# A change to a kernel

A Trainium2 kernel in Tile. Each change is traced through the code before it is run; then its result is given, and at the end why.

## The inputs

From the reference program:

~~~python
D_MODEL = 1024
BATCH = 1
SEQ = 1024
DEPTH = 2
DEC_BATCH = 8
DEC_SEQ = 8
PAST_LEN = 1024
PAGE_SIZE = 128
N_META = 16
CONV_WIDTH = 4
CHUNK = 64
BLOCK = 128
FRONT_PAD = BLOCK - N_META
DN_HEADS = 4
DN_DK = 128
DN_DV = 128
DN_QK = DN_HEADS * DN_DK
DN_V = DN_HEADS * DN_DV
DN_CONV = 2 * DN_QK + DN_V
SSM_HEADS = 4
SSM_HEADDIM = 64
SSM_GROUPS = 2
SSM_STATE = 128
SSM_INNER = SSM_HEADS * SSM_HEADDIM
SSM_BC = SSM_GROUPS * SSM_STATE
SSM_CONV = SSM_INNER + 2 * SSM_BC
SWA_Q_HEADS = 4
SWA_KV_HEADS = 2
SWA_HEAD_DIM = 64
SWA_Q = SWA_Q_HEADS * SWA_HEAD_DIM
SWA_KV = SWA_KV_HEADS * SWA_HEAD_DIM
WINDOW = 128
ROPE_THETA = 10000.0
D_MIX = DN_V + SSM_INNER + SWA_Q
D_FF = -(-8 * D_MODEL // (3 * 256)) * 256
IN_WIDTHS = (DN_CONV, DN_V, DN_HEADS, DN_HEADS, SSM_CONV, SSM_INNER, SSM_HEADS, SWA_Q, SWA_KV, SWA_KV)
D_IN = sum(IN_WIDTHS)
kernel_name = "hymba_style_deltanet_ssd_swa_decoder_step"
~~~

The reference program's inputs, by name, type and shape:

~~~text
x_prompt: float32 [1, 1024, 1024]
x_sample: float32 [8, 8, 1024]
state_dn: float32 [2, 8, 4, 128, 128]
state_dn_conv: float32 [2, 8, 3, 1536]
state_ssm: float32 [2, 8, 4, 64, 128]
state_ssm_conv: float32 [2, 8, 3, 768]
cache_swa_k: float32 [2, 8, 128, 2, 64]
cache_swa_v: float32 [2, 8, 128, 2, 64]
meta_tokens: float32 [16, 1024]
w_in: float32 [2, 1024, 3596]
dn_conv_w: float32 [2, 4, 1536]
dn_a_log: float32 [2, 4]
dn_dt_bias: float32 [2, 4]
dn_norm_w: float32 [2, 128]
ssm_conv_w: float32 [2, 4, 768]
ssm_conv_b: float32 [2, 768]
ssm_a_log: float32 [2, 4]
ssm_dt_bias: float32 [2, 4]
ssm_d: float32 [2, 4]
ssm_norm_w: float32 [2, 256]
swa_sinks: float32 [2, 4]
w_out: float32 [2, 1024, 1024]
g_pre_mix: float32 [2, 1024]
g_post_mix: float32 [2, 1024]
g_pre_ffn: float32 [2, 1024]
g_post_ffn: float32 [2, 1024]
w_ffn_in: float32 [2, 1024, 5632]
w_ffn_out: float32 [2, 2816, 1024]
~~~

## The kernel

This version passes the check below. Parts that the changes do not touch are left out, as marked.

~~~python
from contextlib import ExitStack
import numpy as np
import concourse.bass as bass
import concourse.tile as tile
from concourse import mybir
F32 = mybir.dt.float32
F16 = mybir.dt.float16
I32 = mybir.dt.int32
AF = mybir.ActivationFunctionType
ALU = mybir.AluOpType
AX = mybir.AxisListType
PSUM = bass.MemoryType.PSUM
DRAM = bass.MemoryType.DRAM
DEPTH = 2
NT = 9
NTOK = 1104
D = 1024
NF = 22
WS = 128.0
XS = 4.0
DS = 1.0 / (WS * XS)
GROUPS = ((0, 384), (384, 384), (768, 336))
RW = 1131
HT = NTOK // 2
CH = ((0, 256), (256, 296))
HB = ((0, 512), (1696, 1184))
HS = 0.5 * DS * DS * XS
# ... lines 28 to 33 stand in the diff
    f = np.float32
    ar = np.arange
    j = ar(128)
    seg = np.concatenate([ar(64) // 8, np.full(16, 8)])
# ... lines 38 to 67 left out
    inv = (10000.0 ** (-ar(32) / 32.0)).astype(f)
# ... lines 69 to 93 left out
NG = 23
NOW = -1.0
class Plan:
# ... lines 97 to 99 left out
        self.clk = dict.fromkeys("TVSGD", 0.0)
        self.wr = {}
        self.done = {}
        self.banks, self.start, self.acc = {}, {}, {}
        self.tasks = []
        self.last = 0.0
    @staticmethod
    def box(a):
        row, pn = a.ap[0]
        lo = a.offset % row if row else a.offset
        p0 = a.offset // row if row else 0
        hi = lo + 1 + sum((n - 1) * s for s, n in list(a.ap)[1:])
# ... lines 112 to 189 left out
    def mark(self, *keys):
        for key in keys:
            self.done[key] = self.last
    def add(self, prio, gen):
        self.tasks.append([prio, 0.0, None, gen])
        self.tasks.sort(key=lambda x: x[0])
    def run(self, *until):
        done = self.done
# ... lines 198 to 238 left out
def build(tc, A, depth=DEPTH):
    nc = tc.nc
    P = Plan()
    V, S, G, T, DQ = (P.engine(e, k) for e, k in ((nc.vector, "V"), (nc.scalar, "S"), (nc.gpsimd, "G"),
                                                 (nc.tensor, "T"), (nc.sync, "D")))
    dma = DQ.dma_start
    mark, done = P.mark, P.done
    es = ExitStack()
    def pool(name, bufs=1, space=None, stack=es, **k):
        if space is not None:
            k["space"] = space
        if stack is not es:
            k["reuse_waits"] = "tile"
        return stack.enter_context(tc.tile_pool(name=name, bufs=bufs, **k))
    def act(out, in_, func=AF.Copy, **k):
        S.activation(out=out, in_=in_, func=func, **k)
    def stt(out, a, s, b, op0, op1):
        V.scalar_tensor_tensor(out, a, s, b, op0=op0, op1=op1)
    def tt(out, a, b, op):
        n = 1
        for x in out.shape[1:]:
            n *= x
        t = {k: max(P.clk[k], P.clk["T"]) + P.RATE[k][0] * n for k in "VG"}
        (V if t["V"] <= t["G"] else G).tensor_tensor(out, a, b, op=op)
# ... lines 263 to 267 left out
    MUL, ADD, SUB, MAX = ALU.mult, ALU.add, ALU.subtract, ALU.max
# ... lines 269 to 271 left out
    wp = pool("w", 3)
    xnp = pool("xn")
    sm = pool("small", 2)
    abp = pool("ab", 2)
    bigp = pool("big", NG)
    psd = pool("psd", 2, PSUM)
    psm = pool("psm", 1, PSUM)
    drp = pool("dram", 1, DRAM)
# ... lines 280 to 287 left out
    MHALF, HALF = (cpool.tile([128, NT], F32, name=n) for n in ("mhalf", "half"))
    G.memset(MHALF, -0.5)
    G.memset(HALF, 0.5)
    ident, U, U8, ONES, OB8, SEGM = (K32(n) for n in ("ident", "u", "u8", "ones", "ob8", "segm"))
# ... lines 292 to 298 stand in the diff
        t = psm.tile([128, 512], F32, tag=tag, bufs=n, name="ps_" + tag)
        P.take(tag, n, t)
        return t
    def v4(p):
        return p.rearrange("p (a c) -> p a c", a=4)
    alt = [0]
    def pd(wide=False):
        if wide:
            alt[0] += 1
            k = alt[0] // 2 % 3
            if k:
                return PS("o" if k == 1 else "inv")
        return psd.tile([128, 512], F32, tag="d", name="pd")
    live = [0]
    def room(n):
        return lambda: live[0] + n <= NG
    def hold(n=1):
        live[0] += n
        assert live[0] <= NG, live[0]
    def free(n=1):
        live[0] -= n
    def big(shape, dt, name):
        return bigp.tile(shape, dt, tag="g", name=name)
    def later(key, fn, n=0):
        def g():
            yield (key,)
            fn()
# ... lines 326 to 332 stand in the diff
    def want(key, src, n, where):
        queue.append((key, src, n, where))
    took, split = [0], [0]
    seven = [False]
    def load7(my, key, src):
        r = []
        seven[0] = True
        for z in range(2):
            yield lambda: wfree["raw"] > 0
            wfree["raw"] -= 1
            r.append(rawp.tile([128, 1024], F32, tag="raw", name="raw"))
# ... lines 344 to 347 left out
        for k in range(4):
            yield lambda: split[0] == my and ("ffn", key[1]) in done and wfree["w2"] + wfree["w"] > 0
            where = "w2" if wfree["w2"] else "w"
            wfree[where] -= 1
            w = (w2p[0] if where == "w2" else wp).tile([128, 2, 1024], F16, tag=where, name="wsp")
# ... lines 353 to 360 left out
            elif k == 1:
# ... lines 362 to 365 left out
                tt(c, c, a, SUB)
            elif k == 2:
                yield from put(0, b)
                yield from put(1, d)
                wfree["raw"] += 1
            else:
                yield from put(0, c)
                wfree["raw"] += 1
                split[0] += 1
# ... lines 375 to 380 stand in the diff
            if wfree["raw"] == 0 or took[0] == len(queue) or seven[0]:
                continue
            my = took[0]
            took[0] += 1
            key, src, n, where = queue[my]
            if where == "s":
                yield from load7(my, key, src)
                continue
# ... lines 389 to 407 stand in the diff
                hold()
# ... lines 409 to 419 stand in the diff
    def drop(key):
        w, where = slab.pop(key)
        if where == "g":
            free()
        else:
            wfree[where] += 1
    def first_load(s):
        key = ("wA", 0, s)
        hold(2)
        raw = big([128, 1024], F32, "raw")
# ... lines 430 to 434 left out
        slab[key] = (w, "g")
# ... lines 436 to 441 left out
    def rsqrt(x, C, n, mul, add, tag):
        y = sm.tile([128, n], F32, tag="rq_y" + tag, name="rqy")[:C]
        G.tensor_scalar(y, x, mul, add, op0=MUL, op1=ADD)
        yield None
        power(y, y, -0.5)
        yield None
        return y
    def squares(x, C, i, dst, ss, halves=False):
# ... lines 450 to 459 left out
    def norm_t(xt, C, i, gb, dst, xs, tag, halves=False):
        ss = sm.tile([128, 1], F32, tag="ss" + tag, name="ss")
        squares(xt, C, i, dst, ss, halves)
        yield None
        r = yield from rsqrt(ss[:C], C, 1, 1.0 / (D * XS * XS), EPS / (XS * XS), tag)
        stt(xs[:C], xt[:C], r, gb[:C], MUL, MUL)
        yield None
        for hf in range(2):
            yield "tr" if hf == 0 else "ch"
            p = v4(PS("tr" if hf == 0 else "ch"))
            for a in range(4):
                T.transpose(p[:, a, :C], xs[:C, (hf * 4 + a) * 128:(hf * 4 + a + 1) * 128], ident[:C, :C])
            hi, lo = (dst[:, hf * 4:hf * 4 + 4, z] for z in range(2))
            pc = p[:, :, :C]
            if halves and i == 8:
                hi, lo = (t.rearrange("p k (s c) -> p k s c", s=2)[:, :, :, 512:] for t in (hi, lo))
                pc = pc.rearrange("p k (s c) -> p k s c", s=2)
            else:
                o = at2(i) if halves else i * 128
                hi, lo = (t[:, :, o:o + C] for t in (hi, lo))
            act(hi, pc)
            V.tensor_tensor(lo, pc, hi, op=SUB)
            yield NOW if hf == 0 else None
    def post_norm(C, gb, xt, m, i, dst, halves=False):
        ss = sm.tile([128, 1], F32, tag="ss2", name="ss2")
        squares(m, C, i, dst, ss, halves)
        yield None
        tt(m[:C], m[:C], gb[:C], MUL)
        r = yield from rsqrt(ss[:C], C, 1, 1.0 / D, EPS, "p")
        stt(xt[:C], m[:C], r, xt[:C], MUL, ADD)
        yield None
# ... lines 491 to 494 left out
    def mm3x(out, xh, xl, wh, wl, first, last):
        T.matmul(out, lhsT=xh, rhs=wh, start=first, stop=False)
        T.matmul(out, lhsT=xh, rhs=wl, start=False, stop=False)
        T.matmul(out, lhsT=xl, rhs=wh, start=False, stop=last)
    def dense_ws(p, w, xn, g):
        g0, gn = g
        for kt in range(8):
# ... lines 502 to 505 left out
    def dense_tok(p, X, ws, i, n, kts=range(8)):
        C = tsz(i)
        for kt in kts:
# ... lines 509 to 512 left out
            xh, xl = X(kt, 0, i * 128, C), X(kt, 1, i * 128, C)
# ... lines 514 to 529 left out
    def put_mixed(mx, c0, n, ps, p0=0, pn=128, view=None):
        hi = mx[p0:p0 + pn, 0, c0:c0 + n]
        lo = mx[p0:p0 + pn, 1, c0:c0 + n]
        if view is not None:
            hi, lo = view(hi), view(lo)
        act(hi, ps, scale=XS)
        stt(lo, ps, XS, hi, MUL, SUB)
    def seqv(a):
        return a.rearrange("p (b s) -> p b s", b=8)
    class Layer:
        pass
    LY = [Layer() for _ in range(depth + 1)]
    for l, L in enumerate(LY[:depth]):
# ... lines 543 to 549 stand in the diff
        for s in range(0 if l else 4, 4):
            want(("wA", l, s), A["wtA"][l, s].rearrange("p a b -> p (a b)"), 1024, "g")
        for s in range(4):
            want(("wB", l, s), A["wtB"][l, s].rearrange("p a b -> p (a b)"), 536, ("xn", l, 6))
        for ci in list(range(16, 22)) + [h * 4 + t for h in range(4) for t in (1, 0, 2, 3)]:
            want(("wf", l, ci), A["wf"][l, ci].rearrange("p a b -> p (a b)"), 1024, "w")
        for s in range(8):
            want(("wo", l, s), A["wo"][l, s].rearrange("p a b -> p (a b)"), 1024, ("proj", l) if s > 2 else "w")
        for c in range(NF):
            src = [A["wfi"][l, 2 * c + z].rearrange("p a b -> p (a b)") for z in range(2)]
            if c < NPL:
                for z in range(2):
# ... lines 562 to 588 stand in the diff
        hold()
        tm = big([128, 2, 512], F32, "tm")
        xv = L.xn2.rearrange("p (b k) z (s c) -> s b p k z c", b=2, s=2)
        def put(d, f):
            act(d[:, :, 0], f)
            tt(d[:, :, 1], f, d[:, :, 0], SUB)
        def part(x, q):
            return x[:, :, :, q * 128:min(q * 128 + 128, HT)]
# ... lines 597 to 599 left out
        for q in it:
            f, g = temps(q)
            a11, a12, a21, a22 = (part(xv[s, b], q) for s in range(2) for b in range(2))
# ... lines 603 to 620 left out
        for q in own:
            f, g = temps(q)
            a11, a21 = part(xv[0, 0], q), part(xv[1, 0], q)
# ... lines 624 to 632 left out
    def dense():
        for L in LY[:depth]:
# ... lines 635 to 678 left out
            for h in range(4):
# ... lines 680 to 683 left out
                key = ("wf", l, h * 4 + 3)
# ... lines 685 to 704 left out
            for hf in range(2):
                yield tuple(wo[hf * 4:hf * 4 + 4])
                for i in part:
# ... lines 708 to 711 left out
                    for q in range(2):
                        a = abp.tile([128, 256], F32, tag="a", name="mo")
                        act(a[:C], p[:C, q * 256:q * 256 + 256], scale=DS)
                        key = ("mo", l, i, hf, q)
# ... lines 716 to 722 left out
            L.xn2 = xnp.tile([128, 8, 2, NTOK], F16, tag="xn", name="xn")
            mark(("gains", l))
            for i in range(NT):
# ... lines 726 to 734 left out
                xt = big([128, D], F32, "xt")
# ... lines 736 to 738 left out
                for hf in range(2):
                    p = pd()
                    ws = wo[hf * 4:hf * 4 + 4]
# ... lines 742 to 745 left out
                    else:
                        yield from dense_tok(p, mx, ws, i, 512)
                        act(ms, p[:C], scale=DS)
# ... lines 749 to 751 left out
                P.add(1, out_post(L, i, m, xt))
            for k in wo:
                drop(k)
            free(8)
            P.add(0, when([("xn2", l, i) for i in range(NT)], lambda: free(2)))
# ... lines 757 to 766 stand in the diff
                    pgu = []
                    for gu in range(2):
                        p = pd(True)[:, :gn]
                        pgu.append(p)
                        for kt in range(8):
                            o = gu * 512 + kt % 4 * 128
                            w = slab[wk[kt // 4]][0]
                            mm3(p, w[:, 0, o:o + 128], w[:, 1, o:o + 128], L.xn2[:, kt, 0, g0:g0 + gn],
                                L.xn2[:, kt, 1, g0:g0 + gn], kt == 0, kt == 7)
                            yield NOW
# ... lines 777 to 786 stand in the diff
                        drop(w)
                    mark(("hid", l, c))
                if c == NPL - 1:
                    mark(("plain", l, k))
            yield room(1)
            hold()
            U = big([128, 2, HT], F32, "U")
            xv = L.xn2.rearrange("p (b k) z (s c) -> s b p k z c", b=2, s=2)
# ... lines 795 to 804 stand in the diff
                    w = slab[("wi", l, c, sl)][0][:, o]
                    p = [PS(t) if t != "d" else psd.tile([128, 512], F32, tag="d", name="pd") for t in
                         (("d", "d"), ("inv", "inv"), ("o", "o"), ("tr", "ch"))[turn % 4]]
                    turn += 1
                    for kt in range(4):
                        wh, wl = (w[:, z * 512 + kt * 128:z * 512 + kt * 128 + 128] for z in range(2))
                        x = ops[n][:, kt]
                        for z in range(2):
                            for q, (c0, cn) in zip(p, CH):
                                T.matmul(q[:, :cn], lhsT=wh, rhs=x[:, z, c0:c0 + cn], start=kt + z == 0, stop=False)
                        for q, (c0, cn) in zip(p, CH):
                            T.matmul(q[:, :cn], lhsT=wl, rhs=x[:, 0, c0:c0 + cn], start=False, stop=kt == 3)
                        if kt < 3:
                            yield NOW
                    if o or sl == 3:
# ... lines 820 to 826 stand in the diff
                        elif n == 2:
                            V.tensor_tensor(b1, q, ua, op=ADD)
                            a = abp.tile([128, 384], F32, tag="a", name="a")[:, :cn]
                            act(a, b1, AF.Tanh, scale=DS * 0.5)
                            stt(b1, a, 1.0, b1, ADD, MUL)
# ... lines 832 to 893 stand in the diff
        for i in it:
            C = tsz(i)
            yield room(1)
            hold()
            xt = big([128, D], F32, "xt")
            dma(xt[:C], A["x"][i * 128:i * 128 + C, :])
            yield None
            yield (("gb0",),)
            yield from norm_t(xt, C, i, L.gb0, L.xn, xt, "n")
# ... lines 903 to 907 left out
        V.tensor_reduce(nm, s, axis=AX.X, op=MAX)
        V.tensor_tensor(nm, nm, sink, op=MAX)
        es_ = sm.tile([128, 4], F32, tag="es" + tag, name="es")[:C, :H]
        V.tensor_tensor(es_, sink, nm, op=SUB)
# ... lines 912 to 918 left out
        V.tensor_tensor(dn, dn, es_, op=ADD)
# ... lines 920 to 1061 left out
        o1 = swp.tile([128, 2, 128], F32, name="o1")
# ... lines 1063 to 1067 left out
        V.tensor_tensor(o2, o2, rd.unsqueeze(2).to_broadcast([128, 2, 64]), op=MUL)
# ... lines 1069 to 1078 left out
        q7, q8 = L.qkv[3][:, 1, :], L.qkv[4][:, 0, :]
# ... lines 1080 to 1101 left out
        act(e12, e12, AF.Exp, scale=-1.0)
# ... lines 1103 to 1106 left out
        V.tensor_tensor(s12, s12, e12, op=MUL)
        V.tensor_tensor(q12, s12, s12, op=MUL)
# ... lines 1109 to 1117 left out
        L.dt = s12[:, :, 8:12]
# ... lines 1119 to 1131 left out
        L.gc, L.E, L.gl, L.gls = gc, E, gl, gls
# ... lines 1133 to 1154 left out
        V.tensor_tensor(dec, gt, gc, op=SUB)
# ... lines 1156 to 1169 left out
        key = ("wf", l, ci)
# ... lines 1171 to 1225 left out
        act(lt, lt, AF.Exp, scale=-1.0)
        mk = U[:, None, :] if C == 128 else U8[:80, None, :]
        G.tensor_tensor(lt, lt, mk.to_broadcast([C, n, C]), op=MUL)
    QUADS = ((0, 1, 2, 3), (4, 5, 6, 7), (8,))
# ... lines 1230 to 1232 left out
    def dn_x(L, h, nm):
        def then(u, tmp):
            l, H = L.l, L.HS[h]
            X = H[nm] = {"u": u, "c": compact(u, L.gp.tile([128, 80], F32, tag="c" + nm, bufs=3, name="c" + nm))}
# ... lines 1237 to 1241 left out
            a = L.gp.tile([128, NT], F32, tag="ss" + nm, bufs=3, name="ss" + nm)
# ... lines 1243 to 1260 left out
            b2, d2 = (L.gp.tile([128, NT], F32, tag=n, bufs=3, name=n) for n in ("b2", "d2"))
# ... lines 1262 to 1294 left out
            G.tensor_tensor(M, M, H["b2"][:C, b[0]:b[0] + n].unsqueeze(2).to_broadcast([C, n, C]), op=MUL)
# ... lines 1296 to 1374 left out
    def dn_prep(L):
        l, gc = L.l, L.gc
        for h in range(4):
            H = L.HS[h]
            for b in PAIRS:
# ... lines 1380 to 1383 left out
                X = big([128, 4, 2, 128], F32, "prep")
# ... lines 1385 to 1516 left out
    def dn_gate(L, h, qd, b, og):
        l, dnp, H = L.l, L.dnp, L.HS[h]
        C, n = tsz(b[0]), len(b)
        yield (("og", l, h, qd), ("sz", l, h))
        if qd == 0:
            L.mixed[h] = big([128, 2, NTOK], F16, "mixed")
        sso = sm.tile([128, 4], F32, tag="sso", name="sso")
        src = og
# ... lines 1525 to 1531 stand in the diff
        vts(eq[:C, :n], H["ssq"][:C, b[0]:b[0] + n], EPS, EPS * 128 * 128, ADD, MUL)
        yield None
        V.tensor_tensor(sso[:C, :n], sso[:C, :n], eq[:C, :n], op=ADD)
        f = yield from rsqrt(sso[:C, :n], C, n, 1.0 / 128, 0.0, "o")
        for k0 in range(0, n, 2):
            m = min(2, n - k0)
            on = dnp.tile([128, 2, 128], F32, tag="on", bufs=2, name="on")
            V.tensor_tensor(on[:C, :m], src[:C, k0:k0 + m], f[:, k0:k0 + m].unsqueeze(2).to_broadcast([C, m, 128]),
# ... lines 1540 to 1547 left out
            c0 = (b[0] + k0) * 128
            g_ = dnp.tile([128, 2, 128], F32, tag="on", bufs=2, name="g_")[:, :m, :C]
            szv = H["sz"][:, c0:c0 + m * C].rearrange("p (a c) -> p a c", a=m)
            V.tensor_tensor(g_, p[:, :m, :C], szv, op=MUL)
            hi, lo = (L.mixed[h][:, z, c0:c0 + m * C].rearrange("p (a c) -> p a c", a=m) for z in range(2))
# ... lines 1553 to 1565 left out
        def r2(tag, bufs=1):
# ... lines 1567 to 1610 left out
    def ssm_seq(L):
# ... lines 1612 to 1621 left out
        for i in range(NT):
# ... lines 1623 to 1679 left out
            if i == 8:
                mark(("hT", l))
                later(("hT", l), lambda: dma(A["ssm_p"][l], h2))
                for g in range(2):
# ... lines 1684 to 1706 left out
                    later(("hs", l, g), lambda g=g: dma(A["ssm_s"][l, g], hs[g]), 1)
                    yield None
                free()
            yield None
        yield (("ssm", l, 7), ("ssm", l, 8))
        free(6)
        mark(("ssmend", l))
    def ssm_gate(L, i, y, nwy):
        l, C = L.l, tsz(i)
# ... lines 1716 to 1722 stand in the diff
        r = yield from rsqrt(ss[:C], C, 2, 1.0 / 128, EPS, "y")
        yg = y[:C].rearrange("p (g r) d -> p g (r d)", g=2)
        V.tensor_tensor(yg, yg, r.unsqueeze(2).to_broadcast([C, 2, 128]), op=MUL)
        yield None
        if i == 0:
            for g in range(2):
                L.mixed[4 + g] = big([128, 2, NTOK], F16, "mixed")
# ... lines 1730 to 1733 left out
        for g in range(2):
            hi, lo = (L.mixed[4 + g][:, z, i * 128:i * 128 + C] for z in range(2))
            act(hi, pt_[:, g * 128:g * 128 + C], scale=nwy[:, g:g + 1])
            stt(lo, pt_[:, g * 128:g * 128 + C], nwy[:, g:g + 1], hi, MUL, SUB)
        mark(("ssm", l, i))
        yield None
    def out_post(L, i, m, xt):
        l, C = L.l, tsz(i)
        yield (("out", l, i), ("gains", l))
        yield from post_norm(C, L.gpo, xt, m, i, L.xn2, True)
        dma(xd[2 * l][i * 128:i * 128 + C, :], xt[:C])
        yield from norm_t(xt, C, i, L.gpf, L.xn2, m, "x", True)
# ... lines 1746 to 1781 stand in the diff
        for n, shp in (("cw", [128, 18, 5]), ("vec", [128, 28]), ("nw", [128, 3])):
            t = lpool.tile(shp, F32, tag="lp_" + n, name="lp_" + n)
            dma(t, A[n][l])
            setattr(L, n, t)
        yield room(2)
        hold(2)
        L.csw = []
        for n in ("csa", "csb"):
            L.csw.append(big([128, A[n].shape[1]], F32, n))
# ... lines 1791 to 1797 left out
        act(L.cw, L.cw, scale=0.5)
        L.nwd = sm.tile([128, 1], F32, tag="nwd", name="nwd")
# ... lines 1800 to 1804 left out
    L = LY[0]
    L.xn = xnp.tile([128, 8, 2, NTOK], F16, tag="xn", name="xn")
    hold()
    for L in LY[:depth]:
        order_loads(L)
    L = LY[0]
    it = iter(range(NT))
    L.gb0 = big([128, D], F32, "gb0")
# ... lines 1813 to 1829 left out
    for L in LY[:depth]:
        l = L.l
        mx_st = ExitStack()
        L.gp = pool("gp", 1, stack=mx_st)
        L.coll = L.gp.tile([128, 18, 27], F32, tag="coll", bufs=1, name="coll")
        mark(("gp", l))
        sub = ExitStack()
        L.swp = pool("swa", 1, stack=sub)
# ... lines 1838 to 1842 left out
        sub = ExitStack()
        L.ssp = pool("ssm", 1, stack=sub)
        it = iter(range(NT))
# ... lines 1846 to 1850 left out
        sub = ExitStack()
        L.dnp = pool("dn", 2, stack=sub)
        it = iter([(h, b) for h in range(4) for b in QUADS])
# ... lines 1854 to 1860 left out
        dma(A["cso"][l], L.coll)
        sub.close()
        mx_st.close()
        sub = ExitStack()
        w2p[0] = pool("w2", 3, stack=sub)
        wfree["w2"] = 3
        sst = ExitStack()
        L.stp = pool("st", 1, stack=sst)
        L.st = L.stp.tile([128, 3, 4, 2, HT], F16, name="st")
# ... lines 1870 to 1888 stand in the diff
OUTS = {
    "y": (NTOK, D), "dn_p": (DEPTH, 4, 128, 128), "dn_s": (DEPTH, 4, 128, 8, 128),
    "cso": (DEPTH, 128, 18, 27), "ssm_p": (DEPTH, 128, 256), "ssm_s": (DEPTH, 2, 128, 8, 128),
    "k_p": (DEPTH, 128, 128), "v_p": (DEPTH, 128, 128), "k_s": (DEPTH, 8, 128, 128), "v_s": (DEPTH, 8, 128, 128),
}
def prep(inp):
    a = {k: np.asarray(v) for k, v in inp.items()}
    f = np.float32
    L = a["w_in"].shape[0]
    c = np.ascontiguousarray
    o = {}
    o["x"] = np.concatenate([a["meta_tokens"], a["x_prompt"][0, :1008], a["x_sample"].reshape(64, D),
                             a["x_prompt"][0, 1008:]], 0)
    w = a["w_in"].reshape(L, 8, 128, -1)
    o["wf"] = c(np.stack([w[..., s:s + 128].transpose(0, 2, 1, 3) for s in IN_TILES], 1))
    wq = w[..., 3084:3340].reshape(L, 8, 128, 2, 2, 64).swapaxes(3, 4).reshape(L, 8, 128, 256)
    o["wtA"] = c(np.concatenate([wq, w[..., 3340:3596]], -1).reshape(L, 4, 2, 128, 512).transpose(0, 1, 3, 2, 4))
    wb = np.concatenate([w[..., 2824:3080], w[..., 2048:2056], w[..., 3080:3084]], -1)
    o["wtB"] = c(wb.reshape(L, 4, 2, 128, 268).transpose(0, 1, 3, 2, 4))
    wo = a["w_out"].reshape(L, 4, 2, 128, 2, 512)
# ... lines 1909 to 1915 stand in the diff
    cwt = np.concatenate([cwt, cb], 1)
    o["cw"] = c(cwt.reshape(L, 5, 18, 128).transpose(0, 3, 2, 1))
    vec = np.concatenate([np.zeros((L, 4), f), a["dn_dt_bias"], a["ssm_dt_bias"], a["dn_a_log"], a["ssm_a_log"],
                          a["ssm_d"], a["swa_sinks"]], 1)
    o["vec"] = c(np.broadcast_to(vec[:, None], (L, 128, 28)))
    o["snk"] = c(np.broadcast_to(a["swa_sinks"][:, None, :, None], (L, 4, 4, 8)).reshape(L, 128, 1))
    o["nw"] = c(np.stack([a["dn_norm_w"], a["ssm_norm_w"][:, :128], a["ssm_norm_w"][:, 128:]], 2))
    st = np.concatenate([a["state_dn_conv"], a["state_ssm_conv"]], 3)
    o["cst"] = c(st.reshape(L, 8, 3, 18, 128).transpose(0, 3, 4, 1, 2))
# ... lines 1925 to 1931 left out
def post(r, L=DEPTH):
# ... lines 1933 to 1941 left out
    return tuple(c(t) for t in (
        yp, ys, r["dn_p"][:, None], cp[..., :1536], sp, cp[..., 1536:],
        r["k_p"].reshape(L, 1, 128, 2, 64), r["v_p"].reshape(L, 1, 128, 2, 64),
        r["dn_s"].transpose(0, 3, 1, 2, 4), cS[..., :1536], sS, cS[..., 1536:],
        r["k_s"].reshape(L, 8, 128, 2, 64), r["v_s"].reshape(L, 8, 128, 2, 64)))
def make(arrays, depth=DEPTH):
    import concourse.bacc as bacc
    nc = bacc.Bacc("TRN2", target_bir_lowering=False, num_devices=1)
    A = {n: nc.dram_tensor(n, a.shape, mybir.dt.from_np(a.dtype), kind="ExternalInput").ap()
         for n, a in arrays.items()}
    for n, s in OUTS.items():
        A[n] = nc.dram_tensor(n, s, F32, kind="ExternalOutput").ap()
# ... lines 1954 to 1962 left out
~~~

## The check

Each version is built for the chip and then run in the instruction-level simulator with its race detector on. The run must end, and the outputs must be finite and agree with the reference within bounds. A version can fail by a data race, a semaphore race, a deadlock, NaN or inf, wrong values, a read of memory that it has not written, or a refusal by the build. The simulator fills memory that was never written with NaN and refuses most reads of bytes that still belong to an earlier tile. Tile gives a tile its slot at its first write; tiles of one tag take their slots in the order in which the code first writes them, while other ready work may be reordered; a deadlock over slots is found when the kernel is built.

## Change 1, to the kernel above

~~~diff
--- before.py
+++ after.py
@@ -28,6 +28,9 @@
 NPL = 3
 NPT = 3
 EPS = 1e-6
+FSEQ = (1, 2, 5, 6, 3, 7, 4)
+FW = {1: (0, 0), 2: (1, 0), 5: (0, 1), 6: (1, 1), 3: (1, 1), 7: (0, 0), 4: (1, 0)}
+FT = ((0, 2, 1, 3), (4, 6, 5, 7))
 def tsz(i):
     return 128 if i < 8 else 80
 def const_arrays():
@@ -292,7 +295,6 @@
     id16 = K16("ident")
     zd = drp.tile([depth, NTOK, 256], F32, name="zd")
     od = drp.tile([depth, NT, 128, D], F32, name="od")
-    md = drp.tile([depth, NT, 128, 768], F32, name="md")
     xd = [drp.tile([NTOK, D], F32, name=f"xd{i}") for i in range(2 * depth)]
     def PS(tag):
         n = {"tr": 1, "inv": 2, "ch": 1, "o": 2}[tag]
@@ -326,7 +328,7 @@
             free(n)
             mark((key, "st"))
         P.add(0, g())
-    wfree = {"w": 3, "w2": 0, "f": 0, "raw": 2}
+    wfree = {"w": 3, "w2": 0, "raw": 2}
     w2p = [None]
     slab = {}
     queue = []
@@ -375,6 +377,16 @@
             slab[key + (k,)] = (w, where)
             mark(key + (k,))
             yield NOW
+    def tchain(l, s):
+        return LY[l].tcx[:, s * 2048:s * 2048 + (2048 if s < 5 else 1024)].bitcast(F32)
+    def winograd_t(key, raw):
+        t = tchain(*key[1::2])
+        n = key[2]
+        if n < 7 and n > 4:
+            V.tensor_tensor(t, raw, t, op=SUB)
+            return t
+        V.tensor_tensor(raw, *((t, raw) if n == 7 else (raw, t)), op=SUB)
+        return raw
     def loader():
         while True:
             yield lambda: wfree["raw"] > 0 and took[0] < len(queue) and not seven[0]
@@ -389,19 +401,28 @@
             wfree["raw"] -= 1
             raw = rawp.tile([128, 1024], F32, tag="raw", name="raw")[:, :n]
             dma(raw, src)
+            if where == "t" and key[2] == 5:
+                yield (("tc", key[1]),)
+                dma(tchain(*key[1::2]), A["wfo"][key[1], 0, 0, :, 2 * key[3]:2 * key[3] + n // 512, :]
+                    .rearrange("p a b -> p (a b)"))
             yield None
             def avail():
                 if split[0] != my:
                     return False
+                if where == "t":
+                    return ("ffn", key[1]) in done and (
+                        wfree["w2"] > 0 if key[2] != 4 or key[3] == 5 else live[0] < NG)
                 if where == "f":
-                    return ("ffn", key[1]) in done and wfree["w2"] + wfree["w"] + wfree["f"] > 0
+                    return ("ffn", key[1]) in done and wfree["w2"] + wfree["w"] > 0
                 if where == "w":
                     return wfree["w"] > 0
                 return live[0] < NG and (where == "g" or where in done)
             yield avail
             yield P.clk["V"]
             if where == "f":
-                where = "w2" if wfree["w2"] else "w" if wfree["w"] else "f"
+                where = "w2" if wfree["w2"] else "w"
+            elif where == "t":
+                where = "g" if key[2] == 4 and key[3] < 5 else "w2"
             elif where != "w":
                 where = "g"
             if where == "g":
@@ -409,11 +430,16 @@
             else:
                 wfree[where] -= 1
             split[0] += 1
-            pl, tag = {"g": (bigp, "g"), "f": (bigp, "g"), "w": (wp, "w"), "w2": (w2p[0], "w2")}[where]
+            pl, tag = {"g": (bigp, "g"), "w": (wp, "w"), "w2": (w2p[0], "w2")}[where]
+            x = raw
+            if key[0] == "w2" and key[2] not in (1, 2, 3):
+                x = winograd_t(key, raw)
             w = pl.tile([128, 2, n], F16, tag=tag, name="wsp")
-            act(w[:, 0, :n], raw, scale=WS)
-            stt(w[:, 1, :n], raw, WS, w[:, 0, :n], MUL, SUB)
+            act(w[:, 0, :n], x, scale=WS)
+            stt(w[:, 1, :n], x, WS, w[:, 0, :n], MUL, SUB)
             wfree["raw"] += 1
+            if key[0] == "w2" and key[2:] == (4, 5):
+                mark(("tcend", key[1]))
             slab[key] = (w, where)
             mark(key)
             yield NOW
@@ -543,7 +569,7 @@
         L.l, L.first, L.last = l, l == 0, l == depth - 1
         L.mixed, L.qkv, L.sw, L.kT, L.qT, L.sx, L.SS = {}, [], {}, {}, {}, {}, {}
         L.HS = [{"D": {}, "X": {}} for _ in range(4)]
-        L.hid = []
+        L.hp, L.S2 = [], {}
         L.KSW = lambda n, L=L: L.csw[OSW[n][0]][:, OSW[n][1]:OSW[n][1] + OSW[n][2]]
     def order_loads(L):
         l = L.l
@@ -562,27 +588,71 @@
                     want(("wi", l, c, z), src[z], 1024, "f")
             else:
                 want(("wi", l, c), src, 1024, "s")
-        for qd in range(4):
-            for s in range(6):
-                k = 4 if s < 5 else 2
-                want(("w2", l, qd, s), A["wfo"][l, qd, :, 4 * s:4 * s + k, :].rearrange("p a b -> p (a b)"),
-                     k * 256, "f")
+        items = [(n, s) for n in FSEQ[:5] for s in range(6)]
+        items += [x for s in range(7) for x in ((7, s), (4, s - 1)) if 0 <= x[1] < 6]
+        for n, s in items:
+            r, c = FW[n]
+            k = 2 if s < 5 else 1
+            want(("w2", l, n, s), A["wfo"][l, r, c, :, 2 * s:2 * s + k, :].rearrange("p a b -> p (a b)"),
+                 k * 512, "t")
     def load_g(l, k, t):
         dma(t, A["gains"][l, k:k + 1, :].partition_broadcast(128))
         return t
-    def put_hid(L, c, h, k, a, tail):
-        if tail:
-            d = L.hid[c][:, 1024:1184].rearrange("p (z s c) -> p z s c", z=2, s=2)[:, :, h]
-            a = a[:, 256:]
-        else:
-            o = HB[h][k]
-            d = L.hid[c][:, o:o + 512].rearrange("p (z c) -> p z c", z=2)
-            a = a[:, :256]
-        act(d[:, 0], a)
-        tt(d[:, 1], a, d[:, 0], SUB)
-    def hid_at(L, c, z, i):
-        o = 1024 + z * 80 if i == 8 else HB[i % 2][i // 4] + z * 256 + i // 2 % 2 * 128
-        return L.hid[c][:, o:o + tsz(i)]
+    def hid_out(L, c, h, k):
+        (x, y), o = L.hp[c // 2], c % 2 * HT
+        if k == 0:
+            return [(x[:, o + h * 256:o + h * 256 + 256], 0, 256)]
+        if h == 0:
+            return [(y[:, o:o + 296], 0, 296)]
+        return [(y[:, o + 296:o + HT], 0, 256), (x[:, o + 512:o + HT], 256, 40)]
+    def hid_new(L):
+        L.hp.append(tuple(big([128, RW], F32, "hid") for _ in range(2)))
+    def quarters(L, k):
+        x, y = L.hp[k]
+        for j in range(2):
+            yield x[:, j * HT:j * HT + 512].rearrange("p (h c) -> p h c", h=2)
+        for j in range(2):
+            v = y[:, j * HT:j * HT + HT]
+            yield bass.AP(v.tensor, v.offset, [list(v.ap[0]), [296, 2], [1, 256]])
+    def hid_sums(L):
+        l = L.l
+        yield (("wi", l, NF - 1, 3),)
+        for n in FSEQ:
+            for q in range(6):
+                ks = range(2 * q, min(2 * q + 2, NF // 2))
+                yield tuple(("hid", l, c) for k in ks for c in (2 * k, 2 * k + 1))
+                yield lambda: wfree["w"] > 0
+                wfree["w"] -= 1
+                w = L.S2[n, q] = wp.tile([128, 2, 2, 512], F16, tag="w", name="hsp")
+                for k in ks:
+                    yield P.clk["V"]
+                    a11, a12, a21, a22 = quarters(L, k)
+                    if n == 5:
+                        V.tensor_tensor(a21, a21, a22, op=ADD)
+                    elif n == 6:
+                        V.tensor_tensor(a21, a21, a11, op=SUB)
+                    elif n == 3:
+                        V.tensor_tensor(a12, a12, a21, op=SUB)
+                    elif n == 7:
+                        V.tensor_tensor(a21, a22, a21, op=SUB)
+                    x = {1: a11, 2: a12, 5: a21, 6: a21, 3: a12, 7: a21, 4: a22}[n]
+                    hi, lo = (w[:, k % 2, z].rearrange("p (h c) -> p h c", h=2) for z in range(2))
+                    act(hi, x)
+                    V.tensor_tensor(lo, x, hi, op=SUB)
+                    if n in (3, 4):
+                        free()
+                mark(("S2", l, n, q))
+    def hid_tails(L):
+        l = L.l
+        yield (("tc", l),)
+        for k in range(NF // 2):
+            for h, (x, o) in enumerate(zip(L.hp[k][::-1], (256, 512))):
+                x = x[:, :2 * HT].rearrange("p (j c) -> p j c", j=2)[:, :, o:o + 40]
+                hi, lo = (L.tl[:, k, :, z, h * 40:h * 40 + 40] for z in range(2))
+                act(hi, x)
+                V.tensor_tensor(lo, x, hi, op=SUB)
+            mark(("tl", l, k))
+            yield None
     def combos(L, it, own):
         l = L.l
         yield room(1)
@@ -757,10 +827,10 @@
             yield (("ffn", l),)
             for k, c in [(k, c) for k in range(2) for c in range(NPL)]:
                 wk = [("wi", l, c, z) for z in range(2)]
-                if k == 0:
-                    yield room(1)
-                    hold()
-                    L.hid.append(big([128, 2 * NTOK], F16, "hid"))
+                if k == 0 and c % 2 == 0:
+                    yield room(2)
+                    hold(2)
+                    hid_new(L)
                 for h in range(2):
                     yield tuple(wk) + tuple(("xn2", l, i) for i in (4 * k + h, 4 * k + h + 2, 8 * k))
                     g0, gn = h * HT + CH[k][0], CH[k][1]
@@ -777,10 +847,8 @@
                     a = abp.tile([128, 384], F32, tag="a", name="a")[:, :gn]
                     act(a, pgu[0], AF.Tanh, scale=DS * 0.5)
                     stt(a, a, 1.0, pgu[0], ADD, MUL)
-                    stt(a, a, HS, pgu[1], MUL, MUL)
-                    put_hid(L, c, h, k, a, 0)
-                    if k:
-                        put_hid(L, c, h, k, a, 1)
+                    for o, c0, cn in hid_out(L, c, h, k):
+                        stt(o, a[:, c0:c0 + cn], HS, pgu[1][:, c0:c0 + cn], MUL, MUL)
                     yield NOW
                 if k:
                     for w in wk:
@@ -795,10 +863,10 @@
             ops = {1: xv[0, 0], 2: xv[0, 1], 3: L.st[:, 2], 4: xv[1, 1], 5: L.st[:, 0], 6: L.st[:, 1], 7: xv[1, 0]}
             turn = 0
             for c in range(NPL, NF):
-                yield room(1)
-                hold()
-                hd = big([128, 2 * NTOK], F16, "hid")
-                L.hid.append(hd)
+                if c % 2 == 0:
+                    yield room(2)
+                    hold(2)
+                    hid_new(L)
                 for n, (sl, o) in ((1, (0, 0)), (2, (0, 1)), (6, (1, 0)), (5, (1, 1)), (7, (2, 0)), (3, (2, 1)),
                                    (4, (3, 0))):
                     yield (("wi", l, c, sl),) + tuple(({6: "S1", 7: "S3"}[n], l, q) for q in range(5) if n > 5)
@@ -820,7 +888,7 @@
                         drop(("wi", l, c, sl))
                     for k, (q, (c0, cn)) in enumerate(zip(p, CH)):
                         q = q[:, :cn]
-                        b1, b2 = (hd[:, b:b + 2 * cn].bitcast(F32) for b in ((0, 512)[k], (1696, 1104)[k]))
+                        b1, b2 = hid_out(L, c, 0, k)[0][0], hid_out(L, c, 1, k)
                         ua, ub = U[:, 0, c0:c0 + cn], U[:, 1, c0:c0 + cn]
                         if n == 1:
                             act(ua, q)
@@ -832,62 +900,98 @@
                         elif n == 6:
                             V.tensor_tensor(ua, q, ua, op=ADD)
                         elif n == 5:
-                            act(b2, q)
-                            G.tensor_tensor(ub, ua, b2, op=ADD)
+                            for o, o0, on in b2:
+                                act(o, q[:, o0:o0 + on])
+                                G.tensor_tensor(ub[:, o0:o0 + on], ua[:, o0:o0 + on], o, op=ADD)
                         elif n == 7:
                             V.tensor_tensor(ua, q, ua, op=ADD)
-                            G.tensor_tensor(b2, ua, b2, op=ADD)
+                            for o, o0, on in b2:
+                                G.tensor_tensor(o, ua[:, o0:o0 + on], o, op=ADD)
                         elif n == 3:
                             V.tensor_tensor(ub, q, ub, op=ADD)
-                            stt(ub, ub, HS, b1, MUL, MUL)
-                            put_hid(L, c, 0, k, ub, 0)
+                            stt(b1, ub, HS, b1, MUL, MUL)
                         else:
                             V.tensor_tensor(ua, q, ua, op=ADD)
                             a = abp.tile([128, 384], F32, tag="a", name="a")[:, :cn]
                             act(a, ua, AF.Tanh, scale=DS * 0.5)
                             stt(a, a, 1.0, ua, ADD, MUL)
-                            stt(ua, a, HS, b2, MUL, MUL)
-                            put_hid(L, c, 1, k, ua, 0)
+                            for o, o0, on in b2:
+                                stt(o, a[:, o0:o0 + on], HS, o, MUL, MUL)
                             if k:
-                                put_hid(L, c, 0, k, ub, 1)
-                                put_hid(L, c, 1, k, ua, 1)
                                 mark(("hid", l, c))
                     yield NOW
-            wfree["f"] = 1
             yield tuple(("hid", l, c) for c in range(NF))
-            mark(("hids", l))
-            for qd in range(4):
-                ws = [("w2", l, qd, s) for s in range(6)]
-                for i in range(NT):
-                    C = tsz(i)
-                    if i == 0:
-                        yield tuple(ws[:2])
-                    if qd == 3 and i > 2:
-                        yield (("mt", l, i - 3),)
-                    p = pd(True)
-                    for kt in range(NF):
-                        if i == 0 and kt % 4 == 0:
-                            yield (ws[kt // 4],)
-                        w = slab[ws[kt // 4]][0]
-                        o = (kt % 4) * 256
-                        mm3x(p[:C, :256], hid_at(L, kt, 0, i), hid_at(L, kt, 1, i),
-                             w[:, 0, o:o + 256], w[:, 1, o:o + 256], kt == 0, kt == NF - 1)
-                        if kt % 3 == 2:
+            free()
+            L.tcx = xnp.tile([128, 16 * NTOK], F16, tag="xn", name="tcx")
+            L.tl = L.tcx[:, 11264:14784].rearrange("p (k j z c) -> p k j z c", k=11, j=2, z=2)
+            L.q8 = [L.tcx[:, o:o + 1024].bitcast(F32) for o in (14784, 15808)]
+            mark(("tc", l), ("hids", l))
+            yield (("fp", l),)
+            hold()
+            L.m = {i: big([128, D], F32, "m") if i == 7 else L.fp.tile([128, D], F32, tag="m", bufs=7, name="m")
+                   for i in range(8)}
+            for n in FSEQ:
+                bk = [psd.tile([128, 512], F32, tag="d", name="pd") for _ in range(2)] + [PS("o") for _ in range(2)]
+                for g in ((0,), (1,), (2,), (3,), (4, 5)):
+                    yield tuple((x, l, n, q) for x in ("w2", "S2") for q in g)
+                    ks = range(2 * g[0], min(2 * g[-1] + 2, NF // 2))
+                    for t in (0, 2, 1, 3, 4):
+                        if t == 4:
+                            if n not in (1, 2, 5, 3):
+                                continue
+                            yield tuple(("tl", l, k) for k in ks)
+                            if len(bk) == 4:
+                                bk.append(PS("inv")[:80])
+                        p = bk[t]
+                        for k in ks:
+                            w, x = slab["w2", l, n, k // 2][0], L.S2[n, k // 2]
+                            o = k % 2 * 512
+                            if t < 4:
+                                xh, xl = (x[:, k % 2, z, t * 128:t * 128 + 128] for z in range(2))
+                            else:
+                                xh, xl = (L.tl[:, k, n in (2, 3), z] for z in range(2))
+                            mm3x(p, xh, xl, w[:, 0, o:o + 512], w[:, 1, o:o + 512],
+                                 k == 0, k == NF // 2 - 1)
                             yield NOW
-                        if i == NT - 1 and (kt % 4 == 3 or kt == NF - 1):
-                            drop(ws[kt // 4])
-                        if qd == 3 and i == NT - 1:
-                            free()
-                    if qd < 3:
-                        mq = abp.tile([128, 256], F32, tag="a", name="mq")
-                        act(mq[:C], p[:C, :256], scale=DS)
-                        key = ("mq", l, i, qd)
-                        mark(key)
-                        later(key, lambda i=i, C=C, mq=mq, qd=qd: dma(md[l, i, :C, qd * 256:qd * 256 + 256], mq[:C]))
-                    else:
-                        L.mq[i] = L.fp.tile([128, 256], F32, tag="mq", bufs=3, name="mq")
-                        act(L.mq[i][:C], p[:C, :256], scale=DS)
-                        mark(("fo", l, i))
+                        if g[-1] < 5:
+                            continue
+                        if t == 4:
+                            if n == 1:
+                                act(L.q8[0][:80], p, scale=DS)
+                            elif n == 2:
+                                stt(L.q8[1][:80], p, DS, L.q8[0][:80], MUL, ADD)
+                            elif n == 5:
+                                stt(L.q8[0][:80], p, DS, L.q8[0][:80], MUL, ADD)
+                            else:
+                                yield room(1)
+                                hold()
+                                m = L.m[8] = big([128, D], F32, "m")
+                                act(m[:80, :512], L.q8[1][:80])
+                                stt(m[:80, 512:], p, DS, L.q8[0][:80], MUL, ADD)
+                                mark(("fo", l, 8))
+                            continue
+                        (e0, e1), (o0, o1) = ((L.m[f[t]][:, z * 512:z * 512 + 512] for z in range(2)) for f in FT)
+                        if n == 1:
+                            act(e1, p, scale=DS)
+                        elif n == 2:
+                            stt(e0, p, DS, e1, MUL, ADD)
+                        elif n == 5:
+                            act(o1, p, scale=DS)
+                        elif n == 6:
+                            stt(o0, p, DS, e1, MUL, ADD)
+                            V.tensor_tensor(o1, o0, o1, op=ADD)
+                        elif n == 3:
+                            stt(e1, p, DS, o1, MUL, ADD)
+                            mark(("fo", l, FT[0][t]))
+                        elif n == 7:
+                            stt(o1, p, DS, o1, MUL, ADD)
+                            stt(o0, p, DS, o0, MUL, ADD)
+                        else:
+                            stt(o0, p, DS, o0, MUL, ADD)
+                            mark(("fo", l, FT[1][t]))
+                    for q in g:
+                        drop(("w2", l, n, q))
+                        wfree["w"] += 1
                     yield NOW
         mark(("dense", l))
     def norm0(L, it):
@@ -1525,7 +1629,7 @@
         if C != 128:
             src = dnp.tile([128, 2, 128], F32, tag="on", bufs=2, name="on")
             V.tensor_tensor(src[:C, 0], og[:C, 0], H["qs"][:C], op=ADD)
-        jk = sm.tile([128, 128], F32, tag="jk", bufs=1, name="jk")
+        jk = sm.tile([128, 128], F16, tag="jk", bufs=1, name="jk")
         for k in range(n):
             act(jk[:C], src[:C, k], AF.Square, accum_out=sso[:C, k:k + 1])
         eq = sm.tile([128, 4], F32, tag="eq", name="eq")
@@ -1716,7 +1820,7 @@
         yield (("y", l, i),) + ((("ssm", l, i - 2),) if i > 1 else ())
         yf = y[:C].rearrange("p h d -> p (h d)")
         ss = sm.tile([128, 2], F32, tag="ssy", name="ssy")
-        jk = sm.tile([128, 128], F32, tag="jk", bufs=1, name="jk")
+        jk = sm.tile([128, 128], F16, tag="jk", bufs=1, name="jk")
         for g in range(2):
             act(jk[:C], yf[:, g * 128:g * 128 + 128], AF.Square, scale=0.5 * DS, accum_out=ss[:C, g:g + 1])
         yield None
@@ -1746,36 +1850,48 @@
         free(2)
         mark(("xn2", l, i))
     def ffn_post(L, it):
-        l, fp = L.l, L.fp
-        yield (("hids", l),)
+        l = L.l
+        yield (("fp", l),)
         for i in it:
             C = tsz(i)
-            if i > 1:
-                yield (("fp", l, i - 2), (("x", l, i - 2), "st"))
+            yield (("fo", l, i),)
             if i == 0:
-                L.gq = load_g(l, 3, fp.tile([128, D], F32, tag="gb", bufs=1, name="gb"))
-                if not L.last:
-                    L.gn = load_g(l + 1, 0, fp.tile([128, D], F32, tag="gb2", bufs=1, name="gb2"))
-                    LY[l + 1].xn = xnp.tile([128, 8, 2, NTOK], F16, tag="xn", name="xn")
+                yield room(2)
+                hold(2)
+                L.gq = load_g(l, 3, big([128, D], F32, "gb"))
+                L.jk = big([128, D], F32, "jk")
                 mark(("gain2", l))
-            yield tuple((("mq", l, i, q), "st") for q in range(3)) + (("gain2", l),)
-            mt = fp.tile([128, D], F32, tag="mt", name="mt")
-            dma(mt[:C, 0:768], md[l, i, :C, :])
-            xt = fp.tile([128, D], F32, tag="xt", bufs=2, name="xt")
+            yield (("gain2", l),)
+            yield room(1)
+            hold()
+            xt = big([128, D], F32, "xt")
             dma(xt[:C], xd[2 * l][i * 128:i * 128 + C, :])
-            yield (("fo", l, i),)
-            V.tensor_copy(mt[:C, 768:1024], L.mq[i][:C])
-            mark(("mt", l, i))
-            yield from post_norm(C, L.gq, xt, mt, i, L.xn2 if L.last else LY[l + 1].xn)
+            m = L.m[i]
+            ss = sm.tile([128, 1], F32, tag="ss2", name="ss2")
+            act(L.jk[:C], m[:C], AF.Square, accum_out=ss[:C])
+            yield None
+            V.tensor_tensor(m[:C], m[:C], L.gq[:C], op=MUL)
+            r = yield from rsqrt(ss[:C], C, 1, 1.0 / D, EPS, "p")
+            stt(xt[:C], m[:C], r, xt[:C], MUL, ADD)
+            yield None
             key = ("x", l, i)
             mark(key)
             later(key, lambda i=i, C=C, xt=xt:
                   dma((A["y"] if L.last else xd[2 * l + 1])[i * 128:i * 128 + C, :], xt[:C]))
             if not L.last:
-                yield from norm_t(xt, C, i, L.gn, LY[l + 1].xn, mt, "n")
+                if i == 0:
+                    yield room(1)
+                    hold()
+                    L.gn = load_g(l + 1, 0, big([128, D], F32, "gb2"))
+                    yield (("tcend", l), ("fo", l, 8))
+                    LY[l + 1].xn = xnp.tile([128, 8, 2, NTOK], F16, tag="xn", name="xn")
+                    mark(("gain3", l))
+                yield (("gain3", l),)
+                yield from norm_t(xt, C, i, L.gn, LY[l + 1].xn, m, "n")
                 mark(("xn", l + 1, i))
+            yield ((key, "st"),)
+            free(1 + (i > 6))
             mark(("fp", l, i))
-        mark(("fpend", l, i % 2))
     def setup(L):
         l = L.l
         yield (("wA", 0, 3) if L.first else ("dense", l - 1),)
@@ -1870,19 +1986,21 @@
         it = iter(range(5))
         P.add(2, combos(L, it, (0, 2, 4)))
         P.add(2, combos(L, it, (1, 3)))
+        P.add(2, hid_sums(L))
+        P.add(2, hid_tails(L))
         mark(("ffn", l))
         P.run(("hids", l))
         sst.close()
-        L.fp = pool("ffn", 2, stack=sub)
-        L.mq = {}
+        L.fp = pool("ffn", 1, stack=sub)
+        mark(("fp", l))
         if not L.last:
             P.add(1, setup(LY[l + 1]))
-        it = iter(range(NT))
+        it = iter((0, 1, 2, 3, 8, 4, 5, 6, 7))
         P.add(0, ffn_post(L, it))
         P.add(0, ffn_post(L, it))
         P.run(("dense", l), *(x for i in range(NT) for x in (("fp", l, i), (("x", l, i), "st"))))
-        wfree["w2"] = wfree["f"] = 0
-        free()
+        wfree["w2"] = 0
+        free(2 if L.last else 3)
         sub.close()
     P.run()
     es.close()
@@ -1909,7 +2027,7 @@
     o["wo"] = c(wo.transpose(0, 4, 1, 3, 2, 5).reshape(L, 8, 128, 2, 512))
     wi = a["w_ffn_in"].reshape(L, 2, 4, 128, 2, NF, 128)
     o["wfi"] = c(wi.transpose(0, 5, 1, 3, 4, 2, 6).reshape(L, 2 * NF, 128, 8, 128))
-    o["wfo"] = c(a["w_ffn_out"].reshape(L, NF, 128, 4, 256).transpose(0, 3, 2, 1, 4))
+    o["wfo"] = c(a["w_ffn_out"].reshape(L, NF // 2, 2, 128, 2, 512).transpose(0, 2, 4, 3, 1, 5))
     o["gains"] = c(np.stack([a["g_pre_mix"], a["g_post_mix"], a["g_pre_ffn"], a["g_post_ffn"]], 1))
     cwt = np.concatenate([a["dn_conv_w"], a["ssm_conv_w"]], 2)
     cb = np.concatenate([np.zeros((L, 1, 1536), f), a["ssm_conv_b"][:, None]], 2)
~~~

### Trace

1. Inventory, in diff order.
   - Constants `FSEQ`, `FW`, `FT` are added. The DRAM tile `md` and the `wfree["f"]` credit are removed.
   - `tchain` and `winograd_t` work on F16 tile `tcx` (tag "xn", 16·1104 = 17664 columns).
   - The loader gains where "t": slots in "w2", or in "g" for product 4, s < 5.
   - Weights are queued as 7 products × 6 slabs. `wfo` gets a new layout.
   - The hidden state becomes 11 pairs of F32 [128, 1131] tiles (tag "g"). `put_hid` is replaced by `hid_out`, `quarters`, `hid_sums` and `hid_tails`.
   - The dense output loop uses banks "d"×2, "o"×2 and "inv"×1.
   - `jk` in `dn_gate` and `ssm_gate` becomes F16.
   - `ffn_post` uses "g" tiles. Pool "ffn" holds seven m tiles. The final `free` counts change.

2. Hidden layout. For c=0: k=0 gives x[0:256] and x[256:512]. k=1 gives y[0:296] for h=0, and y[296:552] plus x[512:552] for h=1. For c=1 all offsets add 552, so the last column is 1104, within 1131. `quarters` reads x as (h, 256), and y with step 296 and run 256, ending at 552. Row block 1 is therefore tiles 0,2,1,3 and row block 2 is 4,6,5,7, as `FT` says. The tails are y[256:296] and x[512:552], matching `(256, 512)` on the reversed pair. No byte is read unwritten: each pair waits for `("hid", l, c)` of both c, or for "tc", which follows all hids.

3. Does pair creation miss a c? The plain part makes pairs at c=0 and c=2. The next loop starts at c=3, which uses hp[1], and makes hp[2] at c=4. The last is c=20, hp[10]. The index closes.

4. The product algebra.
   - Sums: n=5 makes a21+a22; n=6 subtracts a11; n=3 makes a12−S2; n=7 makes a22−S2 = a11−a21.
   - Weights: n=5 loads b11 into the chain and makes T1=b12−b11. n=6 makes T2=b22−T1. n=3 uses raw b22. n=7 makes T2−b11 = b22−b12. n=4 makes b21−T2, the negative of the usual term.
   - Outputs: e1=P1; e0=P2+P1; o1=P5; o0=P6+P1; o1=o0+o1; e1=P3+o1 (c12); o1+=P7 (c22); o0+=P7, then o0+=P4 (c21, added because T4 is negated).
   - All four quadrants are right. P1 is still in e1 at n=6, since e1 changes only at n=3.

5. Tile 8. n=1: q8[0]=P1. n=2: q8[1]=P2+P1. n=5 uses T1 with j=0, so q8[0] becomes a1·b12. n=3 uses b22 with j=1, so `m[:80, 512:]` is complete. The tail tile spans 11·2·2·80 = 3520 columns, 11264 to 14784. q8 ends at 16832. The chain ends at 5·2048+1024 = 11264. Nothing overlaps or overruns 17664.

6. Layout of `wfo`: reshape (L,11,2,128,2,512), transposed to (L,2,2,128,11,512). r is the parity of the ff tile, matching c%2. `2*s:2*s+k` with k=1 at s=5 covers tile pair 10; `o = k % 2 * 512` is 0 there.

7. Can chain steps run out of order? `avail` refuses unless `split[0] == my`, and `split[0] += 1` is followed by `winograd_t` with no yield between. The b11 DMA for n=5 is emitted before `avail`, so Tile sees its write before the subtract. The interleave (7,0),(7,1),(4,0),…,(7,5),(4,4),(4,5) only reads T2.

8. Reuse of tag "xn". `tcx` is taken after all hids, so all xn2 reads are already emitted. The next `xn` waits for `("tcend", l), ("fo", l, 8)`. The first follows the last chain read, the second the last q8 and tail reads. No late accessor remains.

9. "w" credits: three. `hid_sums` begins after `("wi", l, NF - 1, 3)`, the last load that may take "w" in this layer. Group (4,5) needs two S2 slabs and two w2 slabs at once, out of three each, delivered in order. Next-layer "w" items queue behind wB, which waits for `("xn", l, 6)`. No cycle appears.

10. "g" credits, NG=23. At c=20: 22 hidden + U = 23, the same peak as before. `free()` then drops U and m[7] is held: 23. `hid_sums` frees x at n=3, after its last read. Could a tail read x later? n=3 needs "w" slots that only come back after product 1 has consumed every `("tl", l, k)`, so no.
   The tightest later point has 11 y, m7, m8, gb, jk, gn, two xt and five product-4 slabs: 11+2+3+2+5 = 23. It exactly fits, so `gain3` waiting for "tcend" cannot starve the loader.
   At the end: i=7 and i=8 each free two, the other tiles one, and `free(2 if L.last else 3)` covers gb, jk, gn. The count balances.

11. Pool close and open: `P.run(("hids", l))` returns after every read of `st` is emitted. `mark(("fp", l))` gates both m creation and `ffn_post`. The keys `("fp", l)` and `("fp", l, i)` differ.

12. PSUM: five accumulation groups stay open across the g loop. Each is in its own tile, hence its own bank, with start at k=0 and stop at k=10. The Trainium skill on PSUM warns that two open groups in one bank and quadrant clear each other's bits; here none share. Each matmul is 512 fp32 columns, one bank. `ffn_post` through `norm_t` uses "tr" and "ch", not these. Every `stt` has at most one PSUM input.

13. Engine legality: the G adds at n=5 and n=7 take SBUF only; at n=5 q is first copied by `act`, and at n=7 V adds q into `ua`. F16 `jk` is scratch and sums go to F32 `accum_out`. Could the squares overflow F16? `ssm_gate` scales by 0.5·DS; the scale of og is set in lines left out, though its normalisation suggests modest values.

14. Space: the old ffn pool was 4·4096 + 2·4096 + 3·1024 = 27648 bytes per partition; the new one is 7·4096 = 28672. The gain is 1024, and `jk` gives back 256. The "g" slot needs 4524 bytes, against 4416 for the old hid. `RW` already exists, but its other uses are left out. The total cannot be formed.

15. Removed waits: the "mq" and "mt" waits went with `md`; m is now read in SBUF after `("fo", l, i)`, and "fo" marks follow both halves' last writes (n=3 for row 1, n=4 for row 2). Releasing xt after `(key, "st")` comes after the store is emitted.

16. Weighing: no fault was found. The riskiest access is the strided y view beside the tails; it closes by `[296, 2], [1, 256]`, which skips the tail columns, and by the hid waits. The remaining doubt is space and the exact 23-slot fit. The forecast is a pass.

Verdict before the run: it passes the check (chance of passing: 77 in 100).

### Result

The version read memory that it had not written, or went out of bounds.

~~~text
RuntimeError: Attempt to read data for sbuf tensor m_13930 (id: 1110) accessed memory that's potentially conflicting with
  - st_7801 (line 1985, 
~~~

## Trying a fix

The message, cut after `line 1985, `, says a read of an `m` tile met bytes that still belong to `st_7801`, the tile of the closed pool "st". Pool "ffn" likely lies over it, so that `m` was never written there. The line `(e0, e1), (o0, o1) = ((L.m[f[t]]... for z in range(2)) for f in FT)` brings this about. Unpacking draws both inner generators first, which exhausts the outer one, and only then runs them. Their shared `f` is `FT[1]` by then, so `e0`, `e1` alias `o0`, `o1` in tiles 4, 6, 5, 7. Tiles 0, 2, 1, 3 stay unwritten, yet `("fo", l, FT[0][t])` lets `ffn_post` square them. The inner views must be built while `f` is current; an inner list does that. The other printed generator unpackings are flat.

~~~diff
--- before.py
+++ after.py
@@ -971,5 +971,5 @@
                                 mark(("fo", l, 8))
                             continue
-                        (e0, e1), (o0, o1) = ((L.m[f[t]][:, z * 512:z * 512 + 512] for z in range(2)) for f in FT)
+                        (e0, e1), (o0, o1) = ([L.m[f[t]][:, z * 512:z * 512 + 512] for z in range(2)] for f in FT)
                         if n == 1:
                             act(e1, p, scale=DS)
~~~

Each inner list is evaluated when the outer generator reaches its `f`, so `e0` and `e1` name row block 1 and both halves of all eight tiles are written before their "fo" marks. The algebra recounts correctly for all four quadrants and tile 8. No slot or byte is added. The risk left is that real waits now reach tiles 0 to 3, which could expose a tight "g" order, or that the numerical bounds fail. A pass is more likely. Chance of passing: 80 in 100.

The patched version passed the check.

The run confirms that binding the four views eagerly cures the fault: row block 1 is written before `ffn_post` reads it. It also shows that the tight "g" count holds in the build and the numerical bounds hold in the simulator; the patched version was not run on a chip. The patch adds no wait to the code and gives up no part of the change. The printed code shows no other nested unpack to mend.

## Why change 1 failed

The rule is one of Python scoping: an inner generator looks up the outer loop's variable when its body runs, not when it is made.

Before the change the output loop had no such binding. `L.mq[i]` was written by its own `act` directly before `mark(("fo", l, i))`, so the mark and the write named one tile.

A chip would be harmed too (not run): rows for tiles 0 to 3 would come from leftover bytes, and n=5's `act(o1, p, scale=DS)` would overwrite P1 in the shared half.

The trace in hindsight. Step 4 went wrong. It checked the algebra ("e1=P1; e0=P2+P1; o1=P5", "P1 is still in e1 at n=6") on the assumption that the `e` and `o` names lie in different tiles, and never evaluated the line that binds them. With t=0 that line makes both pairs halves of `L.m[4]`, so P1 is gone from e1 after n=5.

Step 15 is false for the same reason: "'fo' marks follow both halves' last writes" does not hold for tiles 0 to 3, which have no write before their marks. Step 11 saw the "ffn" pool follow `st` but asked only about reads of `st`, not about who first writes each m tile. Step 16's "no fault was found" falls with these. Its remaining doubt, space and the exact 23-slot fit, did not decide the case: the patched version keeps both and passes.

To carry over. Where a change binds tile views by unpacking nested generator expressions, evaluate the unpack in Python's order, and list for each tile the write that precedes its first read, since a done-mark does not prove a write.
